# A change to a kernel

A Trainium2 kernel in Tile. Each change is traced through the code before it is run; then its result is given, and at the end why.

## The inputs

From the reference program:

~~~python
D_MODEL = 2048
BATCH = 1
SEQ = 256
DEPTH = 1
MIX_WIDTH = D_MODEL
ATTN_WIDTH = MIX_WIDTH // 2
CONV_WIDTH = MIX_WIDTH - ATTN_WIDTH
HEAD_DIM = 128
N_HEADS = ATTN_WIDTH // HEAD_DIM
CONV_GROUP = 128
N_CONV_GROUPS = CONV_WIDTH // CONV_GROUP
CONV_K = 3
IN_WIDTH = 3 * ATTN_WIDTH + 3 * CONV_WIDTH
MOBA_BLOCK = 256
MOBA_TOPK = 3
Q_CHUNK = 32
D_FF = 5632
FFN_CONV_K = 3
EPS = 1e-6
NEG_INF = -1e30
kernel_name = "hybrid_moba_shortconv_convffn_block"
_drawn_inputs = setup_inputs
def setup_inputs(seed: int = 0) -> dict:
    key = jax.random.key(seed)
    ks = jax.random.split(key, 20)
    f32 = jnp.float32
    nrm = lambda k, shape, s: jax.random.normal(k, shape, f32) * s
    gain = lambda k, shape: 1.0 + 0.02 * jax.random.normal(k, shape, f32)
    return {
        "x": jax.random.normal(ks[0], (BATCH, SEQ, D_MODEL), f32),
        "c": jax.random.normal(ks[1], (BATCH, D_MODEL), f32),
        "w_ada": nrm(ks[2], (DEPTH, D_MODEL, 6 * D_MODEL), 0.5 * D_MODEL ** -0.5),
        "b_ada": nrm(ks[3], (DEPTH, 6 * D_MODEL), 0.02),
        "norm1_g": gain(ks[4], (DEPTH, D_MODEL)),
        "w_in": nrm(ks[5], (DEPTH, D_MODEL, IN_WIDTH), D_MODEL ** -0.5),
        "q_norm_g": gain(ks[6], (DEPTH, HEAD_DIM)),
        "k_norm_g": gain(ks[7], (DEPTH, HEAD_DIM)),
        "conv_w": nrm(ks[8], (DEPTH, CONV_K, CONV_WIDTH), CONV_K ** -0.5),
        "conv_b": nrm(ks[9], (DEPTH, CONV_WIDTH), 0.02),
        "attn_out_g": gain(ks[10], (DEPTH, ATTN_WIDTH)),
        "conv_out_g": gain(ks[11], (DEPTH, CONV_WIDTH)),
        "w_out": nrm(ks[12], (DEPTH, MIX_WIDTH, D_MODEL), MIX_WIDTH ** -0.5),
        "norm2_g": gain(ks[13], (DEPTH, D_MODEL)),
        "w_ffn_up": nrm(ks[14], (DEPTH, D_MODEL, 2 * D_FF), D_MODEL ** -0.5),
        "ffn_conv_w": nrm(ks[15], (DEPTH, FFN_CONV_K, 2 * D_FF), FFN_CONV_K ** -0.5),
        "ffn_conv_b": nrm(ks[16], (DEPTH, 2 * D_FF), 0.02),
        "w_ffn_down": nrm(ks[17], (DEPTH, D_FF, D_MODEL), D_FF ** -0.5),
    }
def setup_inputs(seed=0):
    import zlib
    import numpy as np
    out = dict(_drawn_inputs(seed))
    spreads = {}
    factors = {'norm1_g': 7.366,
     'q_norm_g': 8.0,
     'k_norm_g': 8.0,
     'conv_b': 8.0,
     'attn_out_g': 8.0,
     'conv_out_g': 8.0,
     'norm2_g': 8.0,
     'ffn_conv_b': 8.0}
    for name, (base, spread) in spreads.items():
        noise = np.random.default_rng([zlib.crc32(name.encode()), seed]).standard_normal(out[name].shape)
        drawn = base * np.exp(spread * noise) if base else spread * noise
        out[name] = __import__('jax').numpy.asarray(drawn.astype(out[name].dtype))
    for name, factor in factors.items():
        out[name] = (out[name] * factor).astype(out[name].dtype)
    return out
~~~

## The kernel

This version passes the check below. Parts that the changes do not touch are left out, as marked.

~~~python
from contextlib import ExitStack
import concourse.bass as bass
import concourse.tile as tile
from concourse import mybir
from concourse.masks import make_identity
from concourse._compat import with_exitstack
F32 = mybir.dt.float32
F32R = mybir.dt.float32r
AF = mybir.ActivationFunctionType
ALU = mybir.AluOpType
AX = mybir.AxisListType
P = 128
D = 2048
S = 256
NK = D // P
ATT = 1024
HD = 128
NH = 8
DFF = 5632
EPS = 1e-6
SCALE = HD ** -0.5
NEG = -1e30
SH1, SC1, G1, SH2, SC2, G2 = range(6)
CFG = {'ada': [[0, 8, False, 10, 14], [0, 4, False, 3, 7], [1, 4, False, 0, 7], [1, 12, True, 23, 4],
         [4, 0, True, 13, 15], [4, 4, True, 52, 3], [0, 12, False, 25, 9], [2, 0, True, 40, 4],
         [3, 0, True, 44, 0], [3, 8, True, 31, 3], [4, 8, True, 56, 6], [1, 8, False, 14, 9],
         [3, 4, True, 39, 3], [2, 12, False, 48, 4], [4, 12, False, 55, 6], [2, 8, True, 46, 2],
         [2, 4, True, 48, 4], [5, 12, True, 116, 9], [5, 8, False, 110, 10], [5, 4, False, 102, 8],
         [5, 0, False, 89, 15], [3, 12, True, 35, 5]],
 'bufs': [47, 10, 5, 3],
 'order': ['k0', 'q0', 'k1', 'q1', 'v1', 'v0', 'c0', 'x0', 'g0', 'c1', 'x1', 'g1'],
 'segs': [8, 5, 5, 4],
 'heads': [41, 42, 41, 43, 42, 44, 46, 46],
 'head_steps': [1, 1, 2, 3, 4],
 'conv': [[1, 2, 2, 3, 3, 3, 4, 6], [0, 1, 3, 3, 2, 3, 3, 4]],
 'qk': [[1, 2], [1, 1]],
# ... lines 37 to 80 left out
 'h_act': False,
# ... lines 82 to 89 left out
):
    nc = tc.nc
    mm = nc.tensor.matmul
    act = nc.scalar.activation
    V = nc.vector
    const = ctx.enter_context(tc.tile_pool(name="const", bufs=1))
    sb = ctx.enter_context(tc.tile_pool(name="sb", bufs=1))
    ps = ctx.enter_context(tc.tile_pool(name="ps", bufs=1, space=bass.MemoryType.PSUM))
    ctx.enter_context(tc.manual_schedule())
    def bank(name):
        return ps.tile([P, 512], F32, tag="b", bufs=8, name=name)
    def t2k(name, dt=F32):
        return sb.tile([P, 512], dt, tag="t2k", bufs=N_T2K, name=name)
    def t1k(name, dt=F32):
        return sb.tile([P, 256], dt, tag="t1k", bufs=N_T1K, name=name)
    def small(n, name):
        return sb.tile([P, n], F32, tag="small", bufs=16, name=name, padded_shape=[P, 32])
    N_T2K, N_T1K, N_RAW, N_HL = CFG["bufs"]
    def rows(name, srcs):
        n = sum(r for _, r in srcs)
        t = const.tile([n, P], F32, name=name)
        at = 0
        for src, r in srcs:
            nc.scalar.dma_start(t[at:at + r, :], src.rearrange("(r p) -> r p", p=P))
            at += r
        return t, n
    vc, _ = rows("vc", [(c[0], 16)])
    ident = const.tile([P, P], F32, name="ident")
    make_identity(nc, ident)
    ones = const.tile([P, P], F32, name="ones")
    nc.vector.memset(ones, 1.0)
    c32 = const.tile([P, P], F32, name="c32")
    nc.vector.memset(c32, 1.0 / 32.0)
    mask = const.tile([P, 384], F32, name="mask")
# ... lines 124 to 128 left out
    def to_cols(v, n, name):
        p = bank("pv_" + name)
        nc.tensor.transpose(p[:, :n], v[:n, :], ident[:n, :n])
        t = const.tile([P, n], F32, name=name)
        V.tensor_copy(t, p[:, :n])
        return t
    def rsqrt_a(ss, n, scale):
        m, t = small(n, "rsm"), small(n, "rst")
        V.tensor_scalar(m, ss, scale, EPS, op0=ALU.mult, op1=ALU.add)
        act(t, m, AF.Sqrt)
        return m, t
    def rsqrt_b(r, m, t):
        V.reciprocal(out=r, in_=t)
        V.scalar_tensor_tensor(out=t, in0=r, scalar=-0.5, in1=r, op0=ALU.mult, op1=ALU.mult)
        V.tensor_tensor(out=t, in0=t, in1=m, op=ALU.mult)
        V.scalar_tensor_tensor(out=r, in0=t, scalar=1.5, in1=r, op0=ALU.add, op1=ALU.mult)
    def rsqrt(r, ss, n, scale):
        rsqrt_b(r, *rsqrt_a(ss, n, scale))
    pending, ready = [], []
    def want(issue):
        pending.append(issue)
    def load_next():
        if pending:
            t = sb.tile([P, 4, 512], F32, tag="raw", bufs=N_RAW, name="raw")
            pending.pop(0)(t)
            ready.append(t)
    def take():
        t = ready.pop(0)
        return t
    def w_load(w, k0, nk, cols):
        def issue(t):
            if len(cols) == 1:
                a, n = cols[0]
                nc.sync.dma_start(
                    t[:, :nk, :n], w[0, k0 * P:(k0 + nk) * P, a:a + n].rearrange("(k p) f -> p k f", p=P))
            else:
                at = 0
                for a, n in cols:
                    nc.sync.dma_start(
                        t[:, :nk, at:at + n],
                        w[0, k0 * P:(k0 + nk) * P, a:a + n].rearrange("(k p) f -> p k f", p=P))
                    at += n
        return issue
    splits, halfway = [], []
    def split_hi(nk):
        t = take()
        hi = sb.tile([P, 4, 512], F32R, tag="hi", bufs=N_HL, name="hi")
        act(hi[:, :nk], t[:, :nk], AF.Copy)
        halfway.append((t, hi, nk))
    def split_lo():
        t, hi, nk = halfway.pop(0)
        lo = sb.tile([P, 4, 512], F32R, tag="lo", bufs=N_HL, name="lo")
        V.tensor_tensor(out=lo[:, :nk], in0=t[:, :nk], in1=hi[:, :nk].bitcast(F32), op=ALU.subtract)
        splits.append((hi, lo))
        load_next()
    csil = const.tile([P, NK], F32, name="csil")
    crep = const.tile([P, NK, 32], F32, name="crep")
    A1 = const.tile([P, NK], F32, name="A1")
    B1 = const.tile([P, NK], F32, name="B1")
    A2 = const.tile([P, NK], F32, name="A2")
    B2 = const.tile([P, NK], F32, name="B2")
    class Ada:
        def __init__(self, part, c0, pe, n=512):
            self.part, self.c0, self.pe, self.n = part, c0, pe, n
            self.rows = 2048 // n
            self.tiles = NK // self.rows
            self.nch = n // P
            self.acc = None
        def want(self, r):
            a = self.part * D + self.c0 * P
            k0 = r * self.rows
            def issue(t):
                nc.sync.dma_start(self.view(t), w_ada[0, k0 * P:(k0 + self.rows) * P, a:a + self.n]
                                  .rearrange("(k p) f -> p k f", p=P))
            return issue
        def view(self, t):
            return t.rearrange("p a b -> p (a b)").rearrange("p (k f) -> p k f", f=self.n)
        def consume(self, r):
            t = self.view(take())
            if r == self.tiles - 1 and self.gate():
                self.bias = t2k(f"gb{self.part}_{self.c0}")
                a = self.part * D + self.c0 * P
                nc.sync.dma_start(self.bias[0:1, :], b_ada[0:1, a:a + self.n])
            if self.pe:
                if r == 0:
                    self.acc = bank(f"ada{self.part}_{self.c0}")[:, :self.n]
                for j in range(self.rows):
                    q = 32 * (j % 4)
                    mm(self.acc[q:q + 32, :], crep[:, self.rows * r + j, :], t[:, j, :],
                       start=(r == 0 and j < 4), stop=(r == self.tiles - 1 and j >= self.rows - 4),
                       tile_position=(0, q))
            else:
                if r == 0:
                    self.acc = t2k(f"ada{self.part}_{self.c0}")[:, :self.n]
                for j in range(self.rows):
                    i = self.rows * r + j
                    if i == 0:
                        V.tensor_scalar(self.acc, t[:, j, :], csil[:, i:i + 1], None, op0=ALU.mult)
                    else:
                        V.scalar_tensor_tensor(out=self.acc, in0=t[:, j, :], scalar=csil[:, i:i + 1],
                                               in1=self.acc, op0=ALU.mult, op1=ALU.add)
            load_next()
        def gate(self):
            return self.part in (G1, G2)
        def evac(self):
            if self.pe:
                ev = t2k(f"adae{self.part}_{self.c0}")[:, :self.n]
                act(ev, self.acc, AF.Copy)
                self.acc = ev
            if self.gate():
                a, r = self.acc[0:1, :], self.bias[0:1, :]
                V.scalar_tensor_tensor(out=a, in0=r, scalar=32.0 if self.pe else 1.0, in1=a,
                                       op0=ALU.mult, op1=ALU.add)
        def cols(self):
            m = self.nch
            p = bank(f"adac{self.part}_{self.c0}")
            for k in range(m):
                nc.tensor.transpose(p[:, k * P:(k + 1) * P], self.acc[:, k * P:(k + 1) * P], ident)
            z = small(4, "adaz")[:, :m]
            if self.pe:
                V.tensor_reduce(out=z, in_=p[:, :self.n].rearrange("p (k j r) -> p k j r", j=4, r=32)[:, :, :, 0],
                                axis=AX.X, op=ALU.add)
            else:
                for k in range(m):
                    act(self.acc[:, k * P:(k + 1) * P], p[:, k * P:(k + 1) * P], AF.Copy,
                        accum_out=z[:, k:k + 1])
            done.add((self.part, self.c0))
            b = bcol[:, self.part * NK + self.c0:self.part * NK + self.c0 + m]
            s = slice(self.c0, self.c0 + m)
            if self.part in (SH1, SH2):
                V.tensor_tensor(out=(B1 if self.part == SH1 else B2)[:, s], in0=z, in1=b, op=ALU.add)
            else:
                A, g = (A1, g1n) if self.part == SC1 else (A2, g2n)
                V.scalar_tensor_tensor(out=z, in0=z, scalar=1.0, in1=b, op0=ALU.add, op1=ALU.add)
                V.tensor_tensor(out=A[:, s], in0=z, in1=g[:, s], op=ALU.mult)
        def spread(self):
            p = bank(f"adab{self.part}_{self.c0}")
            mm(p, c32 if self.pe else ones, self.acc, start=True, stop=True)
            act(self.acc, p, AF.Copy)
            gB[self.part, self.c0 // 4] = self.acc
    gB = {}
    slots, tasks, extra = [], {}, {}
    def at(i, f, *a):
        tasks.setdefault(i, []).append((CFG["cls"].get(f.__name__, 0), f, a))
    done = set()
    hT = {}
    pacc = {}
    mainp = {}
    QK = ["q0", "k0", "v0", "q1", "k1", "v1"]
    CV = ["c0", "x0", "g0", "c1", "x1", "g1"]
    COL = {"q0": 0, "q1": 1, "k0": 2, "k1": 3, "v0": 4, "v1": 5, "g0": 6, "g1": 7, "c0": 8, "c1": 9,
           "x0": 10, "x1": 11}
    ORDER = CFG["order"]
    SLICES = [(0, 4), (4, 8), (8, 12), (12, 16)]
    def halves(v):
        return v[:, :256], v[:, 256:]
    def mm_tok(key, hi, lo, kts, nk, first, last, by_t=False):
        if first:
            mainp[key] = [bank(f"m{key}{t}") for t in range(2)]
        order = [(k, t) for t in range(2) for k in range(nk)] if by_t else [(k, t) for k in range(nk) for t in range(2)]
        for k, t in order:
            o = mainp[key][t]
            a, b = (v[:, t * P:(t + 1) * P] for v in kts[k])
            mm(o, a, hi[:, k], start=(first and k == 0), stop=False)
            mm(o, a, lo[:, k], start=False, stop=False)
            mm(o, b, hi[:, k], start=False, stop=(last and k == nk - 1))
    def evac_in(f, si):
        for t in range(2):
            p = mainp[f, si][t]
            if si == len(SLICES) - 1:
                done.add(f)
            if si == 0:
                pacc[f, t] = t2k(f"pa_{f}{t}")
                act(pacc[f, t], p, AF.Copy)
            else:
                V.tensor_tensor(out=pacc[f, t], in0=p, in1=pacc[f, t], op=ALU.add)
    in_last = {}
    for si, (ka, kb) in enumerate(SLICES):
        for f in ORDER:
            n = 4 if kb - ka == 4 else 3
            for k in range(ka, kb, n):
                first, last = k == ka, k + n == kb
                def go(hi, lo, f=f, si=si, k=k, n=n, first=first, last=last):
                    mm_tok((f, si), hi, lo, [halves(hT[k + j]) for j in range(n)], n, first, last)
                slots.append((w_load(w_in, k, n, [(COL[f] * 512, 512)]), n, go))
            at(len(slots), evac_in, f, si)
            if si == len(SLICES) - 1:
                in_last[f] = len(slots)
    N_IN = len(slots)
    mixT = {}
    x1, x1T = {}, {}
    ss2 = const.tile([P, 4, 2], F32, name="ss2")
    rAC = {}
    def load_x():
        for t in range(2):
            for f in range(4):
                x1[t, f] = t2k(f"x1_{t}{f}")
                nc.sync.dma_start(x1[t, f], x[0, t * P:(t + 1) * P, f * 512:(f + 1) * 512])
    def evac_a(f):
        done.add("ea")
        for t in range(2):
            y = t2k(f"y{f}{t}")
            V.scalar_tensor_tensor(out=y, in0=mainp["A", f][t], scalar=rAC["A"][:, t:t + 1], in1=gB[G1, f],
                                   op0=ALU.mult, op1=ALU.mult)
            V.tensor_tensor(out=x1[t, f], in0=y, in1=x1[t, f], op=ALU.add)
    def evac_c(f):
        assert "ea" in done and "part" in done
        done.add(f"ev{f}")
        for t in range(2):
            y = t2k(f"z{f}{t}")
            V.scalar_tensor_tensor(out=y, in0=mainp["C", f][t], scalar=rAC["C"][:, t:t + 1], in1=gB[G1, f],
                                   op0=ALU.mult, op1=ALU.mult)
            V.tensor_tensor(out=x1[t, f], in0=y, in1=x1[t, f], op=ALU.add)
    ya = {}
    def hold_a(f):
        for t in range(2):
            ya[t, f] = t2k(f"y{f}{t}")
            act(ya[t, f], mainp["A", f][t], AF.Copy, scale=rAC["A"][:, t:t + 1])
    def evac_out(f):
        done.add(f"ev{f}")
        for t in range(2):
            y = ya[t, f]
            V.scalar_tensor_tensor(out=y, in0=mainp["C", f][t], scalar=rAC["C"][:, t:t + 1], in1=y,
                                   op0=ALU.mult, op1=ALU.add)
            V.tensor_tensor(out=y, in0=y, in1=gB[G1, f], op=ALU.mult)
            V.tensor_tensor(out=x1[t, f], in0=y, in1=x1[t, f], op=ALU.add)
    def sq_out(f):
        assert f"ev{f}" in done
        done.add(f"sq{f}")
        for t in range(2):
            act(t2k("x1s"), x1[t, f], AF.Square, accum_out=ss2[:, f, t:t + 1])
# ... lines 360 to 370 left out
    def ss_part():
        assert {"sq0", "sq1", "sq2"} <= done
        done.add("part")
        V.tensor_reduce(out=ss2[:, 3], in_=ss2[:, :3].rearrange("p f t -> p t f"), axis=AX.X, op=ALU.add)
        V.tensor_scalar(ss2[:, 3], ss2[:, 3], 1.0 / D, EPS, op0=ALU.mult, op1=ALU.add)
        act(small(2, "pre"), ss2[:, 3], AF.Sqrt)
    seq = [(g, part, k) for part, k0 in (("A", 0), ("C", 8)) for k in (k0, k0 + 4) for g in (0, 1)]
    seq += [(g, part, k) for g in (2, 3) for part, k0 in (("A", 0), ("C", 8)) for k in (k0, k0 + 4)]
    for n, (f, part, k) in enumerate(seq):
        def go(hi, lo, part=part, f=f, k=k, tf=n == len(seq) - 1):
            mm_tok((part, f), hi, lo, [halves(mixT[k + j]) for j in range(4)], 4, k % 8 == 0, k % 8 == 4, tf)
        slots.append((w_load(w_out, k, 4, [(f * 512, 512)]), 4, go))
# ... lines 383 to 392 left out
    N_OUT = len(slots)
    h2T, gT, zp = {}, {}, {}
    def norm2():
        assert {"tr0", "tr1", "tr2", "tr3"} <= done
        assert all((part, c) in done for part in (SC2, SH2) for c in (0, 4, 8, 12))
        m, q, r = small(2, "n2m"), small(2, "n2q"), small(2, "n2r")
        for t in range(2):
            act(t2k("x1s"), x1[t, 3], AF.Square, accum_out=q[:, t:t + 1])
        V.scalar_tensor_tensor(out=m, in0=q, scalar=1.0 / D, in1=ss2[:, 3], op0=ALU.mult, op1=ALU.add)
        act(q, m, AF.Sqrt)
        rsqrt_b(r, m, q)
        d = t1k("n2d")
        for t in range(2):
            V.tensor_scalar(d[:, t * P:(t + 1) * P], ident, r[:, t:t + 1], None, op0=ALU.mult)
        p = bank("n2b")
        mm(p[:, :256], ones, d, start=True, stop=True)
        h2_chunks(range(16), p[:, :256])
    def h2_chunks(ks, rB):
        ts = {}
        for n in range(len(ks) + 1):
# ... lines 413 to 458 left out
    def up_gate(grp):
        g, u = uy.pop(grp)
        V.tensor_tensor(out=g, in0=g, in1=u, op=ALU.mult)
        hi, lo = t2k(f"gh{grp}", F32R), t2k(f"gl{grp}", F32R)
        act(hi, g, AF.Copy)
        V.tensor_tensor(out=lo, in0=g, in1=hi.bitcast(F32), op=ALU.subtract)
        for j in range(2):
            gT[2 * grp + j] = (hi[:, j * 256:(j + 1) * 256], lo[:, j * 256:(j + 1) * 256])
# ... lines 467 to 482 left out
    def gate_down(f):
        assert f"ed{len(SEGS) - 2}{f}" in done
        done.add(f"gd{f}")
        for t in range(2):
            V.tensor_tensor(out=dacc[t, f], in0=dacc[t, f], in1=gB[G2, f], op=ALU.mult)
            V.tensor_tensor(out=x1[t, f], in0=dacc[t, f], in1=x1[t, f], op=ALU.add)
# ... lines 489 to 492 left out
    for seg, (ga, gb_) in enumerate(SEGS):
        for ks in ((0, 16),):
            for grp in range(ga, gb_):
                for k in range(ks[0], ks[1], 4):
                    def go(hi, lo, grp=grp, k=k, ks=ks):
                        if k == ks[0]:
                            zp[grp] = [bank(f"z{grp}_{ft}") for ft in range(4)]
                        order = [(j, ft) for ft in range(4) for j in range(4)]
                        if grp == 0:
                            order.sort()
                        for j, ft in order:
                            xt = h2T[k + j]
                            first, last = k + j == ks[0], k + j == ks[1] - 1
                            o = zp[grp][ft]
                            wh, wl = hi[:, j, ft * P:(ft + 1) * P], lo[:, j, ft * P:(ft + 1) * P]
                            if last:
                                mm(o[:, :256], wl, xt[:, :256], start=False, stop=False)
                            mm(o, wh, xt, start=first, stop=last)
                            if not last:
                                mm(o[:, :256], wl, xt[:, :256], start=False, stop=False)
# ... lines 513 to 516 left out
        ka, kb = 2 * ga, 2 * gb_
# ... lines 518 to 529 left out
        for f, k, n in parts:
            def go(hi, lo, seg=seg, f=f, k=k, n=n, ka=ka, kb=kb):
                last = k + n == kb
                mm_tok(("D", seg, f), hi, lo, [gT[k + j] for j in range(n)], n, k == ka, last,
                       last and seg == len(SEGS) - 1)
            slots.append((w_load(w_down, k, n, [(f * 512, 512)]), n, go))
            if k + n == kb:
                at(len(slots), evac_down, seg, f)
    def spread_loads(g, a, span):
        for r in range(g.tiles):
            s = a + r * span // g.tiles
            extra.setdefault(s, []).append((g, r))
        at(s + 1, g.evac)
        at(s + 2, g.spread if g.part in (G1, G2) else g.cols)
        if g.part == SH1:
            at(s + 3, h_chunks, range(g.c0, g.c0 + g.nch))
    ada_init = [Ada(SC1, 0, True), Ada(SH1, 0, True)]
    def h_chunks(ks):
        assert (SC1, ks[0]) in done and (SH1, ks[0]) in done
        ts = {}
        for n in range(len(ks) + 1):
            if n < len(ks):
                k = ks[n]
                xt = xnT[k // 2][:, (k % 2) * 256:(k % 2) * 256 + 256]
                t = ts[k] = t1k("hf")
                if CFG["h_act"]:
                    act(t, xt, AF.Identity, scale=A1[:, k:k + 1], bias=B1[:, k:k + 1])
                else:
                    V.tensor_scalar(t, xt, A1[:, k:k + 1], B1[:, k:k + 1], op0=ALU.mult, op1=ALU.add)
                hT[k] = t2k(f"h{k}", F32R)
                act(hT[k][:, :256], t, AF.Copy)
            if n:
                k = ks[n - 1]
                V.tensor_tensor(out=hT[k][:, 256:], in0=ts[k], in1=hT[k][:, :256].bitcast(F32), op=ALU.subtract)
    for part, c0, pe, a, span in CFG["ada"]:
        spread_loads(Ada(part, c0, pe), a, span)
    ssq = const.tile([P, 32], F32, name="ssq")
    rqk = const.tile([P, 32], F32, name="rqk")
    ssA = const.tile([P, 2], F32, name="ssA")
    def col(which, t, h):
        return (h // 4) * 16 + (0 if which == "q" else 8) + t * 4 + h % 4
    def qk_stat(f):
        which, half = f[0], int(f[1])
        done.add(f + "s")
        assert f in done
        for t in range(2):
            y = t2k("sqj")
            for j in range(4):
                i = col(which, t, 4 * half + j)
                act(y[:, j * P:(j + 1) * P], pacc[f, t][:, j * P:(j + 1) * P], AF.Square,
                    accum_out=ssq[:, i:i + 1])
    def qk_rs(half):
        return ssq[:, 16 * half:16 * half + 16], rqk[:, 16 * half:16 * half + 16]
    rs = {}
    def qk_root(half):
        assert f"q{half}s" in done and f"k{half}s" in done
        rs[half] = rsqrt_a(qk_rs(half)[0], 16, 1.0 / HD)
    def qk_norm(half):
        rsqrt_b(qk_rs(half)[1], *rs[half])
        done.add(f"qk{half}")
        for w in "qk":
            for t in range(2):
                i = col(w, t, 4 * half)
                p3 = pacc[f"{w}{half}", t].rearrange("p (h d) -> p h d", d=HD)
                V.tensor_tensor(out=p3, in0=p3, in1=rqk[:, i:i + 4].unsqueeze(2).to_broadcast([P, 4, HD]),
                                op=ALU.mult)
    att = {}
    def att_t(h):
        assert f"qk{h // 4}" in done
        p = bank(f"at{h}")
        for i, w in enumerate("qk"):
            for t in range(2):
                nc.tensor.transpose(p[:, i * 256 + t * P:i * 256 + (t + 1) * P],
                                    pacc[f"{w}{h // 4}", t][:, (h % 4) * P:(h % 4 + 1) * P], ident)
        qT, kT = t1k("qT"), t1k("kT")
        act(qT, p[:, :256], AF.Copy, scale=gq)
        act(kT, p[:, 256:], AF.Copy, scale=gk)
        att[h] = [qT, kT]
# ... lines 608 to 613 left out
        V.tensor_tensor(out=s, in0=p[:, :384], in1=mask, op=ALU.add)
        m, z = small(2, "m"), small(2, "z")
        V.reduce_max(out=m[:, 0:1], in_=s[:, :128], axis=AX.X)
        V.reduce_max(out=m[:, 1:2], in_=s[:, 128:], axis=AX.X)
# ... lines 618 to 620 left out
        att[h] = s, z
    def att_n(h):
        s, z = att[h]
        r = small(2, "r")
        V.reciprocal(out=r, in_=z)
        V.tensor_scalar(s[:, :128], s[:, :128], r[:, 0:1], None, op0=ALU.mult)
        V.tensor_scalar(s[:, 128:], s[:, 128:], r[:, 1:2], None, op0=ALU.mult)
        att[h] = s
    def att_p(h):
        s = att[h]
        p = bank(f"ap{h}")
        for j in range(3):
            nc.tensor.transpose(p[:, j * P:(j + 1) * P], s[:, j * P:(j + 1) * P], ident)
        pt = t2k("pt")[:, :384]
        act(pt, p[:, :384], AF.Copy)
        att[h] = pt
    def mix_tile(k, src, gcol):
        mixT[k] = t2k(f"mix{k}", F32R)
        q, y = t1k("sq"), t1k("my")
        act(y, src, AF.Copy, scale=gcol)
        act(mixT[k][:, :256], y, AF.Copy)
        act(q, src, AF.Square)
        V.tensor_tensor(out=mixT[k][:, 256:], in0=y, in1=mixT[k][:, :256].bitcast(F32), op=ALU.subtract)
        return q
    def att_o(h):
        assert f"v{h // 4}" in done
        pt = att[h]
        p = bank(f"ao{h}")
        v = [pacc[f"v{h // 4}", t][:, (h % 4) * P:(h % 4 + 1) * P] for t in range(2)]
        mm(p[:, :256], v[0], pt[:, :256], start=True, stop=False)
        mm(p[:, 128:256], v[1], pt[:, 256:], start=False, stop=True)
        att[h] = (p, mix_tile(h, p[:, :256], gA[:, h:h + 1]))
    def att_q(h):
        p, q = att.pop(h)
        done.add(f"ss{h}")
        for t in range(2):
            mm(p[:, 256 + t:257 + t], q[:, t * P:(t + 1) * P], ones[:, 0:1], start=True, stop=True)
        assert h == 0 or "ss0" in done
        if h == 0:
            V.tensor_copy(ssA, p[:, 256:258])
        else:
            V.tensor_tensor(out=ssA, in0=p[:, 256:258], in1=ssA, op=ALU.add)
    def out_norm(w, s):
        assert all(f"ss{h}" in done for h in range(8)) if w == "A" else {"cq0", "cq1"} <= done
        r = const.tile([P, 2], F32, name="r" + w)
        rsqrt(r, s, 2, 1.0 / ATT)
        rAC[w] = r
    for half in range(2):
        for w in "qk":
            at(in_last[f"{w}{half}"], qk_stat, f"{w}{half}")
        at(in_last[f"k{half}"] + CFG["qk"][half][0], qk_root, half)
        at(in_last[f"k{half}"] + CFG["qk"][half][1], qk_norm, half)
        for j in range(4):
            h = 4 * half + j
            for i, f in zip([0] + CFG["head_steps"], (att_t, att_s, att_n, att_p, att_o, att_q)):
                at(CFG["heads"][h] + i, f, h)
    at(CFG["norms"][0], out_norm, "A", ssA)
    ssC = const.tile([P, 2], F32, name="ssC")
    cv, cq = {}, {}
    def conv_p(half):
        assert f"c{half}" in done and f"x{half}" in done
        done.add(f"p{half}")
        for t in range(2):
            a, b = pacc[f"c{half}", t], pacc[f"x{half}", t]
            V.tensor_tensor(out=a, in0=a, in1=b, op=ALU.mult)
    def tr_tok(f, h):
        p = bank(f"tr{f}{h}")
        for k in range(2):
            for t in range(2):
                nc.tensor.transpose(p[:, k * 256 + t * P:k * 256 + (t + 1) * P],
                                    pacc[f, t][:, (2 * h + k) * P:(2 * h + k + 1) * P], ident)
        return p
# ... lines 693 to 706 left out
    def conv_g(half, h):
        assert f"g{half}" in done
        done.add(f"gm{half}{h}")
        p = tr_tok(f"g{half}", h)
        for k in range(2):
            y = cv[4 * half + 2 * h + k]
            V.tensor_tensor(out=y, in0=p[:, k * 256:(k + 1) * 256], in1=y, op=ALU.mult)
    def conv_m(half, h):
        assert f"gm{half}{h}" in done
        for k in range(2):
            i = 4 * half + 2 * h + k
            cq[i] = mix_tile(8 + i, cv.pop(i), gC[:, i:i + 1])
    def conv_q(half):
        done.add(f"cq{half}")
        assert "cq0" in done
        p = bank(f"cq{half}")
        for j in range(4):
            q = cq.pop(4 * half + j)
            for t in range(2):
                mm(p[:, t * 4 + j:t * 4 + j + 1], q[:, t * P:(t + 1) * P], ones[:, 0:1], start=True, stop=True)
        r = small(2, "cqs")
        V.tensor_reduce(out=r, in_=p[:, :8].rearrange("p (t j) -> p t j", t=2), axis=AX.X, op=ALU.add)
        if half == 0:
            V.tensor_copy(ssC, r)
        else:
            V.tensor_tensor(out=ssC, in0=r, in1=ssC, op=ALU.add)
    for half in range(2):
# ... lines 734 to 745 left out
    LA = CFG["la"]
    consume = []
    steps = [("a", g, r) for g in ada_init for r in range(g.tiles)]
    consume += steps[:-1] + [("w", 0), steps[-1], ("w", 1)]
    for i in range(len(slots)):
        if i + LA < len(slots):
            consume.append(("w", i + LA))
        consume += [("a", g, r) for g, r in extra.get(i, [])]
    for e in consume:
        want(slots[e[1]][0] if e[0] == "w" else e[1].want(e[2]))
    load_next()
    load_next()
    xr = []
    for t in range(2):
        r = sb.tile([P, 4, 512], F32, tag="hi", bufs=N_HL, name="xr").rearrange("p a b -> p (a b)")
        nc.sync.dma_start(r, x[0, t * P:(t + 1) * P, :])
        xr.append(r)
    for _ in range(N_RAW - 2):
        load_next()
    ccol = to_cols(vc, 16, "ccol")
    act(csil, ccol, AF.Silu)
    v1, n1 = rows("v1", [(norm1_g[0], 16), (norm2_g[0], 16), (conv_w[0, 0], 8), (conv_w[0, 1], 8),
                         (conv_w[0, 2], 8), (conv_b[0], 8), (attn_out_g[0], 8), (conv_out_g[0], 8),
                         (q_norm_g[0], 1), (k_norm_g[0], 1)])
    v2, n2 = rows("v2", [(b_ada[0], 96)])
    V.tensor_copy(crep, csil.unsqueeze(2).to_broadcast([P, NK, 32]))
    for _, g, r in steps[:4]:
        g.consume(r)
    v1c = to_cols(v1, n1, "v1c")
    bcol = to_cols(v2, n2, "bcol")
    g1n, g2n = v1c[:, 0:16], v1c[:, 16:32]
    cw = [v1c[:, 32 + 8 * k:40 + 8 * k] for k in range(3)]
    cb, gA, gC = v1c[:, 56:64], v1c[:, 64:72], v1c[:, 72:80]
    gq, gk = v1c[:, 80:81], v1c[:, 81:82]
    s = small(8, "n1s")
    junk = [t2k("j1") for _ in range(4)]
    for t in range(2):
# ... lines 783 to 785 left out
    V.tensor_reduce(out=s2, in_=s.rearrange("p (t j) -> p t j", t=2), axis=AX.X, op=ALU.add)
    r1 = small(2, "n1r")
    rsqrt(r1, s2, 2, 1.0 / D)
    for t in range(2):
        V.tensor_scalar(xr[t], xr[t], r1[:, t:t + 1], None, op0=ALU.mult)
    for _, g, r in steps[4:6]:
        g.consume(r)
    xnT = {}
    for j in range(8):
        p = bank(f"xn{j}")
        for k in range(2):
            for t in range(2):
                nc.tensor.transpose(p[:, k * 256 + t * P:k * 256 + (t + 1) * P],
                                    xr[t][:, (2 * j + k) * P:(2 * j + k + 1) * P], ident)
        xnT[j] = t2k(f"xnT{j}")
        act(xnT[j], p, AF.Copy)
    for _, g, r in steps[6:-1]:
        g.consume(r)
    split_hi(slots[0][1])
    split_lo()
    steps[-1][1].consume(steps[-1][2])
    for g in ada_init:
        g.evac()
    for g in ada_init:
        g.cols()
    h_chunks(range(4))
    split_hi(slots[1][1])
    split_lo()
    vf = [rows(f"vf{k}", [(src, 88)])[0] for k, src in
          enumerate((fcw[0, 0], fcw[0, 1], fcw[0, 2], fcb[0]))]
    fcols = []
    def ffn_cols():
        for k, v in enumerate(vf):
            fcols.append(to_cols(v, 88, f"fc{k}"))
# ... lines 820 to 836 left out
        hi, lo = splits.pop(0)
# ... lines 838 to 841 left out
        for _, f, a in sorted(tasks[i], key=lambda e: e[0]):
            f(*a)
_INS = ['x', 'c', 'w_ada', 'b_ada', 'norm1_g', 'w_in', 'q_norm_g', 'k_norm_g', 'conv_w', 'conv_b',
        'attn_out_g', 'conv_out_g', 'w_out', 'norm2_g', 'w_ffn_up', 'ffn_conv_w', 'ffn_conv_b',
        'w_ffn_down']
_OUTS = [((1, 256, 2048), 'float32')]
def kernel(**inputs):
# ... lines 849 to 855 left out
    for name in _INS:
        a = _np.ascontiguousarray(inputs[name])
        arrays[f"in_{name}_dram"] = a
        args.append(nc.dram_tensor(f"in_{name}_dram", a.shape, _mybir.dt.from_np(a.dtype), kind="ExternalInput").ap())
    for i, (shape, dtype) in enumerate(_OUTS):
        dt = _mybir.dt.from_np(_np.dtype(dtype))
        args.append(nc.dram_tensor(f"out_{i}_dram", shape, dt, kind="ExternalOutput").ap())
# ... lines 863 to 868 left out
~~~

## The check

Each version is built for the chip and then run in the instruction-level simulator with its race detector on. The run must end, and the outputs must be finite and agree with the reference within bounds. A version can fail by a data race, a semaphore race, a deadlock, NaN or inf, wrong values, a read of memory that it has not written, or a refusal by the build. The simulator fills memory that was never written with NaN and refuses most reads of bytes that still belong to an earlier tile. Tile gives a tile its slot at its first write; tiles of one tag take their slots in the order in which the code first writes them, while other ready work may be reordered; a deadlock over slots is found when the kernel is built. The race detector takes semaphore waits and drains, with what follows from them, as order. Queue order serves between TensorE's matmuls and transposes, except in the row-tile case below; on another engine it does not order a compute instruction's write after an earlier compute instruction's read, whatever the distance. It also counts as data races, when nothing orders them, two engines on one PSUM bank and 32-partition quadrant, reads included; two matmuls from different row tiles of one tiling mode into one bank and quadrant; and two Pool instructions in which different Q7 cores both read or both write the same 16 partitions, the cores being counted from each operand's start partition. A wait on an engine's compute instruction covers its earlier compute instructions. Most reads of SBUF or PSUM bytes last written under another tensor's name are refused, padding included.

## Change 1, to the kernel above

~~~diff
--- before.py
+++ after.py
@@ -21,19 +21,19 @@
 SCALE = HD ** -0.5
 NEG = -1e30
 SH1, SC1, G1, SH2, SC2, G2 = range(6)
-CFG = {'ada': [[0, 8, False, 10, 14], [0, 4, False, 3, 7], [1, 4, False, 0, 7], [1, 12, True, 23, 4],
-         [4, 0, True, 13, 15], [4, 4, True, 52, 3], [0, 12, False, 25, 9], [2, 0, True, 40, 4],
-         [3, 0, True, 44, 0], [3, 8, True, 31, 3], [4, 8, True, 56, 6], [1, 8, False, 14, 9],
-         [3, 4, True, 39, 3], [2, 12, False, 48, 4], [4, 12, False, 55, 6], [2, 8, True, 46, 2],
-         [2, 4, True, 48, 4], [5, 12, True, 116, 9], [5, 8, False, 110, 10], [5, 4, False, 102, 8],
-         [5, 0, False, 89, 15], [3, 12, True, 35, 5]],
- 'bufs': [47, 10, 5, 3],
+CFG = {'ada': [[1, 2, 256, True, 0, 2], [0, 2, 256, True, 2, 2], [1, 4, 512, False, 3, 6], [0, 4, 512, True, 4, 6],
+         [1, 8, 1024, False, 9, 11], [0, 8, 512, True, 11, 6], [0, 12, 512, True, 14, 6],
+         [2, 0, 1024, False, 22, 14], [2, 8, 1024, False, 30, 18], [4, 0, 1024, False, 37, 18],
+         [3, 0, 1024, False, 44, 16], [4, 8, 512, True, 46, 6], [4, 12, 512, True, 50, 6], [3, 8, 512, True, 52, 6],
+         [3, 12, 512, True, 54, 6], [5, 0, 1024, False, 90, 16], [5, 8, 1024, False, 100, 16]],
+ 'bufs': [39, 10, 5, 3, 4],
  'order': ['k0', 'q0', 'k1', 'q1', 'v1', 'v0', 'c0', 'x0', 'g0', 'c1', 'x1', 'g1'],
+ 'pairs': ['k', 'q', 'v', 'c', 'x', 'g'],
  'segs': [8, 5, 5, 4],
- 'heads': [41, 42, 41, 43, 42, 44, 46, 46],
+ 'heads': [36, 37, 38, 39, 40, 41, 42, 43],
  'head_steps': [1, 1, 2, 3, 4],
  'conv': [[1, 2, 2, 3, 3, 3, 4, 6], [0, 1, 3, 3, 2, 3, 3, 4]],
- 'qk': [[1, 2], [1, 1]],
+ 'qk': [[1, 1], [1, 1]],
  'norms': [51, 55],
  'x1': 44,
  'fcols': 12,
@@ -78,7 +78,8 @@
          'qk_root': 0,
          'evac_out': 0},
  'la': 2,
- 'h_act': False,
+ 'h_act': True,
+ 'h_lag': 1,
  'hi_late': [2, 3, 7, 9, 14, 16, 22, 35, 36, 39, 45, 55, 58, 74, 79, 84, 85, 86, 89, 92, 106, 109, 113, 120,
              121, 137, 139, 145, 148, 149, 155, 165, 169, 187, 188, 199]}
 @with_exitstack
@@ -104,7 +105,9 @@
         return sb.tile([P, 256], dt, tag="t1k", bufs=N_T1K, name=name)
     def small(n, name):
         return sb.tile([P, n], F32, tag="small", bufs=16, name=name, padded_shape=[P, 32])
-    N_T2K, N_T1K, N_RAW, N_HL = CFG["bufs"]
+    def t4k(name):
+        return sb.tile([P, 1024], F32, tag="t4k", bufs=N_T4K, name=name)
+    N_T2K, N_T1K, N_RAW, N_HL, N_T4K = CFG["bufs"]
     def rows(name, srcs):
         n = sum(r for _, r in srcs)
         t = const.tile([n, P], F32, name=name)
@@ -188,8 +191,8 @@
     A2 = const.tile([P, NK], F32, name="A2")
     B2 = const.tile([P, NK], F32, name="B2")
     class Ada:
-        def __init__(self, part, c0, pe, n=512):
-            self.part, self.c0, self.pe, self.n = part, c0, pe, n
+        def __init__(self, part, c0, n, pe):
+            self.part, self.c0, self.n, self.pe = part, c0, n, pe
             self.rows = 2048 // n
             self.tiles = NK // self.rows
             self.nch = n // P
@@ -206,27 +209,27 @@
         def consume(self, r):
             t = self.view(take())
             if r == self.tiles - 1 and self.gate():
-                self.bias = t2k(f"gb{self.part}_{self.c0}")
                 a = self.part * D + self.c0 * P
-                nc.sync.dma_start(self.bias[0:1, :], b_ada[0:1, a:a + self.n])
-            if self.pe:
-                if r == 0:
-                    self.acc = bank(f"ada{self.part}_{self.c0}")[:, :self.n]
-                for j in range(self.rows):
+                self.bias = []
+                for i in range(0, self.n, 512):
+                    b = t2k(f"gb{self.part}_{self.c0}")
+                    nc.sync.dma_start(b[0:1, :], b_ada[0:1, a + i:a + i + 512])
+                    self.bias.append(b)
+            if r == 0:
+                what = f"ada{self.part}_{self.c0}"
+                self.acc = (bank(what) if self.pe else t4k(what) if self.n > 512 else t2k(what))[:, :self.n]
+            for j in range(self.rows):
+                i = self.rows * r + j
+                if self.pe:
                     q = 32 * (j % 4)
-                    mm(self.acc[q:q + 32, :], crep[:, self.rows * r + j, :], t[:, j, :],
+                    mm(self.acc[q:q + 32, :], crep[:, i, :], t[:, j, :],
                        start=(r == 0 and j < 4), stop=(r == self.tiles - 1 and j >= self.rows - 4),
                        tile_position=(0, q))
-            else:
-                if r == 0:
-                    self.acc = t2k(f"ada{self.part}_{self.c0}")[:, :self.n]
-                for j in range(self.rows):
-                    i = self.rows * r + j
-                    if i == 0:
-                        V.tensor_scalar(self.acc, t[:, j, :], csil[:, i:i + 1], None, op0=ALU.mult)
-                    else:
-                        V.scalar_tensor_tensor(out=self.acc, in0=t[:, j, :], scalar=csil[:, i:i + 1],
-                                               in1=self.acc, op0=ALU.mult, op1=ALU.add)
+                elif i == 0:
+                    V.tensor_scalar(self.acc, t[:, j, :], csil[:, i:i + 1], None, op0=ALU.mult)
+                else:
+                    V.scalar_tensor_tensor(out=self.acc, in0=t[:, j, :], scalar=csil[:, i:i + 1],
+                                           in1=self.acc, op0=ALU.mult, op1=ALU.add)
             load_next()
         def gate(self):
             return self.part in (G1, G2)
@@ -236,23 +239,27 @@
                 act(ev, self.acc, AF.Copy)
                 self.acc = ev
             if self.gate():
-                a, r = self.acc[0:1, :], self.bias[0:1, :]
-                V.scalar_tensor_tensor(out=a, in0=r, scalar=32.0 if self.pe else 1.0, in1=a,
-                                       op0=ALU.mult, op1=ALU.add)
+                for i, b in enumerate(self.bias):
+                    a = self.acc[0:1, i * 512:(i + 1) * 512]
+                    V.scalar_tensor_tensor(out=a, in0=b[0:1, :], scalar=32.0 if self.pe else 1.0, in1=a,
+                                           op0=ALU.mult, op1=ALU.add)
         def cols(self):
             m = self.nch
-            p = bank(f"adac{self.part}_{self.c0}")
-            for k in range(m):
-                nc.tensor.transpose(p[:, k * P:(k + 1) * P], self.acc[:, k * P:(k + 1) * P], ident)
-            z = small(4, "adaz")[:, :m]
-            if self.pe:
-                V.tensor_reduce(out=z, in_=p[:, :self.n].rearrange("p (k j r) -> p k j r", j=4, r=32)[:, :, :, 0],
-                                axis=AX.X, op=ALU.add)
-            else:
-                for k in range(m):
-                    act(self.acc[:, k * P:(k + 1) * P], p[:, k * P:(k + 1) * P], AF.Copy,
-                        accum_out=z[:, k:k + 1])
-            done.add((self.part, self.c0))
+            z = small(8, "adaz")[:, :m]
+            for h in range(0, m, 4):
+                n = min(4, m - h)
+                p = bank(f"adac{self.part}_{self.c0}")
+                for k in range(n):
+                    nc.tensor.transpose(p[:, k * P:(k + 1) * P], self.acc[:, (h + k) * P:(h + k + 1) * P], ident)
+                if self.pe:
+                    V.tensor_reduce(out=z[:, h:h + n],
+                                    in_=p[:, :n * P].rearrange("p (k j r) -> p k j r", j=4, r=32)[:, :, :, 0],
+                                    axis=AX.X, op=ALU.add)
+                else:
+                    for k in range(n):
+                        act(self.acc[:, (h + k) * P:(h + k + 1) * P], p[:, k * P:(k + 1) * P], AF.Copy,
+                            accum_out=z[:, h + k:h + k + 1])
+            done.update((self.part, self.c0 + k) for k in range(m))
             b = bcol[:, self.part * NK + self.c0:self.part * NK + self.c0 + m]
             s = slice(self.c0, self.c0 + m)
             if self.part in (SH1, SH2):
@@ -262,10 +269,12 @@
                 V.scalar_tensor_tensor(out=z, in0=z, scalar=1.0, in1=b, op0=ALU.add, op1=ALU.add)
                 V.tensor_tensor(out=A[:, s], in0=z, in1=g[:, s], op=ALU.mult)
         def spread(self):
-            p = bank(f"adab{self.part}_{self.c0}")
-            mm(p, c32 if self.pe else ones, self.acc, start=True, stop=True)
-            act(self.acc, p, AF.Copy)
-            gB[self.part, self.c0 // 4] = self.acc
+            for i in range(0, self.n, 512):
+                p = bank(f"adab{self.part}_{self.c0}")
+                a = self.acc[:, i:i + 512]
+                mm(p, c32 if self.pe else ones, a, start=True, stop=True)
+                act(a, p, AF.Copy)
+                gB[self.part, self.c0 // 4 + i // 512] = a
     gB = {}
     slots, tasks, extra = [], {}, {}
     def at(i, f, *a):
@@ -279,7 +288,7 @@
     COL = {"q0": 0, "q1": 1, "k0": 2, "k1": 3, "v0": 4, "v1": 5, "g0": 6, "g1": 7, "c0": 8, "c1": 9,
            "x0": 10, "x1": 11}
     ORDER = CFG["order"]
-    SLICES = [(0, 4), (4, 8), (8, 12), (12, 16)]
+    SLICES = [(0, 2), (2, 4), (4, 8), (8, 16)]
     def halves(v):
         return v[:, :256], v[:, 256:]
     def mm_tok(key, hi, lo, kts, nk, first, last, by_t=False):
@@ -303,14 +312,29 @@
             else:
                 V.tensor_tensor(out=pacc[f, t], in0=p, in1=pacc[f, t], op=ALU.add)
     in_last = {}
+    def pair_load(k, f):
+        def issue(t):
+            nc.sync.dma_start(t.rearrange("p (k h) f -> p k (h f)", k=2),
+                              w_in[0, k * P:(k + 2) * P, COL[f] * 512:COL[f] * 512 + 1024]
+                              .rearrange("(k p) f -> p k f", p=P))
+        return issue
     for si, (ka, kb) in enumerate(SLICES):
+        if kb - ka == 2:
+            for w in CFG["pairs"]:
+                def go(hi, lo, w=w, si=si, ka=ka):
+                    for h in range(2):
+                        mm_tok((f"{w}{h}", si), hi[:, h::2], lo[:, h::2], [halves(hT[ka + j]) for j in range(2)], 2,
+                               True, True)
+                slots.append((pair_load(ka, w + "0"), 4, go))
+                for h in range(2):
+                    at(len(slots), evac_in, f"{w}{h}", si)
+            continue
         for f in ORDER:
-            n = 4 if kb - ka == 4 else 3
-            for k in range(ka, kb, n):
-                first, last = k == ka, k + n == kb
-                def go(hi, lo, f=f, si=si, k=k, n=n, first=first, last=last):
-                    mm_tok((f, si), hi, lo, [halves(hT[k + j]) for j in range(n)], n, first, last)
-                slots.append((w_load(w_in, k, n, [(COL[f] * 512, 512)]), n, go))
+            for k in range(ka, kb, 4):
+                first, last = k == ka, k + 4 == kb
+                def go(hi, lo, f=f, si=si, k=k, first=first, last=last):
+                    mm_tok((f, si), hi, lo, [halves(hT[k + j]) for j in range(4)], 4, first, last)
+                slots.append((w_load(w_in, k, 4, [(COL[f] * 512, 512)]), 4, go))
             at(len(slots), evac_in, f, si)
             if si == len(SLICES) - 1:
                 in_last[f] = len(slots)
@@ -394,7 +418,7 @@
     h2T, gT, zp = {}, {}, {}
     def norm2():
         assert {"tr0", "tr1", "tr2", "tr3"} <= done
-        assert all((part, c) in done for part in (SC2, SH2) for c in (0, 4, 8, 12))
+        assert all((part, c) in done for part in (SC2, SH2) for c in range(16))
         m, q, r = small(2, "n2m"), small(2, "n2q"), small(2, "n2r")
         for t in range(2):
             act(t2k("x1s"), x1[t, 3], AF.Square, accum_out=q[:, t:t + 1])
@@ -535,17 +559,17 @@
             slots.append((w_load(w_down, k, n, [(f * 512, 512)]), n, go))
             if k + n == kb:
                 at(len(slots), evac_down, seg, f)
+    ready_at = {}
     def spread_loads(g, a, span):
         for r in range(g.tiles):
             s = a + r * span // g.tiles
             extra.setdefault(s, []).append((g, r))
         at(s + 1, g.evac)
-        at(s + 2, g.spread if g.part in (G1, G2) else g.cols)
-        if g.part == SH1:
-            at(s + 3, h_chunks, range(g.c0, g.c0 + g.nch))
-    ada_init = [Ada(SC1, 0, True), Ada(SH1, 0, True)]
+        at(s + 2, g.spread if g.gate() else g.cols)
+        ready_at.update({(g.part, g.c0 + k): s + 2 for k in range(g.nch)})
+    ada_init = [Ada(SC1, 0, 256, True), Ada(SH1, 0, 256, True)]
     def h_chunks(ks):
-        assert (SC1, ks[0]) in done and (SH1, ks[0]) in done
+        assert all((part, k) in done for k in ks for part in (SC1, SH1))
         ts = {}
         for n in range(len(ks) + 1):
             if n < len(ks):
@@ -561,8 +585,13 @@
             if n:
                 k = ks[n - 1]
                 V.tensor_tensor(out=hT[k][:, 256:], in0=ts[k], in1=hT[k][:, :256].bitcast(F32), op=ALU.subtract)
-    for part, c0, pe, a, span in CFG["ada"]:
-        spread_loads(Ada(part, c0, pe), a, span)
+    for part, c0, n, pe, a, span in CFG["ada"]:
+        spread_loads(Ada(part, c0, n, pe), a, span)
+    by_slot = {}
+    for k in range(2, NK):
+        by_slot.setdefault(max(ready_at[SC1, k], ready_at[SH1, k]) + CFG["h_lag"], []).append(k)
+    for i, ks in by_slot.items():
+        at(i, h_chunks, ks)
     ssq = const.tile([P, 32], F32, name="ssq")
     rqk = const.tile([P, 32], F32, name="rqk")
     ssA = const.tile([P, 2], F32, name="ssA")
@@ -594,6 +623,7 @@
                 V.tensor_tensor(out=p3, in0=p3, in1=rqk[:, i:i + 4].unsqueeze(2).to_broadcast([P, 4, HD]),
                                 op=ALU.mult)
     att = {}
+    ssC = const.tile([P, 2], F32, name="ssC")
     def att_t(h):
         assert f"qk{h // 4}" in done
         p = bank(f"at{h}")
@@ -650,16 +680,22 @@
         mm(p[:, :256], v[0], pt[:, :256], start=True, stop=False)
         mm(p[:, 128:256], v[1], pt[:, 256:], start=False, stop=True)
         att[h] = (p, mix_tile(h, p[:, :256], gA[:, h:h + 1]))
+    sums = {}
+    def add_square(w, q, first, last):
+        if first:
+            sums[w] = q
+            return
+        V.tensor_tensor(out=sums[w], in0=sums[w], in1=q, op=ALU.add)
+        if last:
+            p = bank("ss" + w)
+            for t in range(2):
+                mm(p[:, t:t + 1], sums[w][:, t * P:(t + 1) * P], ones[:, 0:1], start=True, stop=True)
+            V.tensor_copy(ssA if w == "A" else ssC, p[:, :2])
     def att_q(h):
-        p, q = att.pop(h)
+        _, q = att.pop(h)
         done.add(f"ss{h}")
-        for t in range(2):
-            mm(p[:, 256 + t:257 + t], q[:, t * P:(t + 1) * P], ones[:, 0:1], start=True, stop=True)
-        assert h == 0 or "ss0" in done
-        if h == 0:
-            V.tensor_copy(ssA, p[:, 256:258])
-        else:
-            V.tensor_tensor(out=ssA, in0=p[:, 256:258], in1=ssA, op=ALU.add)
+        add_square("A", q, len([1 for g in range(8) if f"ss{g}" in done]) == 1,
+                   all(f"ss{g}" in done for g in range(8)))
     def out_norm(w, s):
         assert all(f"ss{h}" in done for h in range(8)) if w == "A" else {"cq0", "cq1"} <= done
         r = const.tile([P, 2], F32, name="r" + w)
@@ -668,14 +704,14 @@
     for half in range(2):
         for w in "qk":
             at(in_last[f"{w}{half}"], qk_stat, f"{w}{half}")
-        at(in_last[f"k{half}"] + CFG["qk"][half][0], qk_root, half)
-        at(in_last[f"k{half}"] + CFG["qk"][half][1], qk_norm, half)
+        i = max(in_last[f"{w}{half}"] for w in "qk")
+        at(i + CFG["qk"][half][0], qk_root, half)
+        at(i + CFG["qk"][half][1], qk_norm, half)
         for j in range(4):
             h = 4 * half + j
             for i, f in zip([0] + CFG["head_steps"], (att_t, att_s, att_n, att_p, att_o, att_q)):
                 at(CFG["heads"][h] + i, f, h)
     at(CFG["norms"][0], out_norm, "A", ssA)
-    ssC = const.tile([P, 2], F32, name="ssC")
     cv, cq = {}, {}
     def conv_p(half):
         assert f"c{half}" in done and f"x{half}" in done
@@ -718,18 +754,8 @@
             cq[i] = mix_tile(8 + i, cv.pop(i), gC[:, i:i + 1])
     def conv_q(half):
         done.add(f"cq{half}")
-        assert "cq0" in done
-        p = bank(f"cq{half}")
         for j in range(4):
-            q = cq.pop(4 * half + j)
-            for t in range(2):
-                mm(p[:, t * 4 + j:t * 4 + j + 1], q[:, t * P:(t + 1) * P], ones[:, 0:1], start=True, stop=True)
-        r = small(2, "cqs")
-        V.tensor_reduce(out=r, in_=p[:, :8].rearrange("p (t j) -> p t j", t=2), axis=AX.X, op=ALU.add)
-        if half == 0:
-            V.tensor_copy(ssC, r)
-        else:
-            V.tensor_tensor(out=ssC, in0=r, in1=ssC, op=ALU.add)
+            add_square("C", cq.pop(4 * half + j), half == 0 and j == 0, half == 1 and j == 3)
     for half in range(2):
         xl, gl = in_last[f"x{half}"], in_last[f"g{half}"]
         o = CFG["conv"][half]
@@ -746,21 +772,19 @@
     LA = CFG["la"]
     consume = []
     steps = [("a", g, r) for g in ada_init for r in range(g.tiles)]
-    consume += steps[:-1] + [("w", 0), steps[-1], ("w", 1)]
+    consume += steps[:2] + [("w", 0)] + steps[2:] + [("w", 1)]
     for i in range(len(slots)):
         if i + LA < len(slots):
             consume.append(("w", i + LA))
         consume += [("a", g, r) for g, r in extra.get(i, [])]
     for e in consume:
         want(slots[e[1]][0] if e[0] == "w" else e[1].want(e[2]))
-    load_next()
-    load_next()
     xr = []
     for t in range(2):
         r = sb.tile([P, 4, 512], F32, tag="hi", bufs=N_HL, name="xr").rearrange("p a b -> p (a b)")
         nc.sync.dma_start(r, x[0, t * P:(t + 1) * P, :])
         xr.append(r)
-    for _ in range(N_RAW - 2):
+    for _ in range(N_RAW):
         load_next()
     ccol = to_cols(vc, 16, "ccol")
     act(csil, ccol, AF.Silu)
@@ -769,14 +793,6 @@
                          (q_norm_g[0], 1), (k_norm_g[0], 1)])
     v2, n2 = rows("v2", [(b_ada[0], 96)])
     V.tensor_copy(crep, csil.unsqueeze(2).to_broadcast([P, NK, 32]))
-    for _, g, r in steps[:4]:
-        g.consume(r)
-    v1c = to_cols(v1, n1, "v1c")
-    bcol = to_cols(v2, n2, "bcol")
-    g1n, g2n = v1c[:, 0:16], v1c[:, 16:32]
-    cw = [v1c[:, 32 + 8 * k:40 + 8 * k] for k in range(3)]
-    cb, gA, gC = v1c[:, 56:64], v1c[:, 64:72], v1c[:, 72:80]
-    gq, gk = v1c[:, 80:81], v1c[:, 81:82]
     s = small(8, "n1s")
     junk = [t2k("j1") for _ in range(4)]
     for t in range(2):
@@ -788,27 +804,36 @@
     rsqrt(r1, s2, 2, 1.0 / D)
     for t in range(2):
         V.tensor_scalar(xr[t], xr[t], r1[:, t:t + 1], None, op0=ALU.mult)
-    for _, g, r in steps[4:6]:
+    for _, g, r in steps[:2]:
         g.consume(r)
+    v1c = to_cols(v1, n1, "v1c")
+    bcol = to_cols(v2, n2, "bcol")
+    g1n, g2n = v1c[:, 0:16], v1c[:, 16:32]
+    cw = [v1c[:, 32 + 8 * k:40 + 8 * k] for k in range(3)]
+    cb, gA, gC = v1c[:, 56:64], v1c[:, 64:72], v1c[:, 72:80]
+    gq, gk = v1c[:, 80:81], v1c[:, 81:82]
     xnT = {}
-    for j in range(8):
-        p = bank(f"xn{j}")
-        for k in range(2):
-            for t in range(2):
-                nc.tensor.transpose(p[:, k * 256 + t * P:k * 256 + (t + 1) * P],
-                                    xr[t][:, (2 * j + k) * P:(2 * j + k + 1) * P], ident)
-        xnT[j] = t2k(f"xnT{j}")
-        act(xnT[j], p, AF.Copy)
-    for _, g, r in steps[6:-1]:
+    def xn_cols(js):
+        for j in js:
+            p = bank(f"xn{j}")
+            for k in range(2):
+                for t in range(2):
+                    nc.tensor.transpose(p[:, k * 256 + t * P:k * 256 + (t + 1) * P],
+                                        xr[t][:, (2 * j + k) * P:(2 * j + k + 1) * P], ident)
+            xnT[j] = t2k(f"xnT{j}")
+            act(xnT[j], p, AF.Copy)
+    xn_cols([0])
+    ada_init[0].evac()
+    split_hi(slots[0][1])
+    xn_cols([1, 2])
+    ada_init[0].cols()
+    split_lo()
+    for _, g, r in steps[2:]:
         g.consume(r)
-    split_hi(slots[0][1])
-    split_lo()
-    steps[-1][1].consume(steps[-1][2])
-    for g in ada_init:
-        g.evac()
-    for g in ada_init:
-        g.cols()
-    h_chunks(range(4))
+    ada_init[1].evac()
+    ada_init[1].cols()
+    h_chunks(range(2))
+    xn_cols(range(3, 8))
     split_hi(slots[1][1])
     split_lo()
     vf = [rows(f"vf{k}", [(src, 88)])[0] for k, src in
~~~

### Trace

1. Hunks in order.
- `CFG`: new `ada` list (part, c0, n, pe, a, span); `bufs` goes from `[47, 10, 5, 3]` to `[39, 10, 5, 3, 4]`; new `pairs`; new `heads`, `qk`, `h_act`, `h_lag`. `segs` stays `[8, 5, 5, 4]`.
- New `t4k` tag, [P,1024] with 4 buffers.
- `Ada`: widths 256, 512 and 1024; bias in pieces; `cols` and `spread` loop over 512-column pieces, one bank each.
- `SLICES` becomes (0,2), (2,4), (4,8), (8,16), with `pair_load` and paired matmuls.
- `norm2` and `h_chunks` asserts widened; `ready_at` and `by_slot` place `h_chunks`.
- `add_square` replaces the matmul per head or conv tile with a running sum in t1k.
- Prologue: consume order, loads, `xn_cols` split in three.

2. Space. Before: 47·2 + 10·1 + 5·8 + 6·8 KiB = 192 KiB. After: 39·2 + 4·4 + 10 + 40 + 48 = 192 KiB. `small` and the consts keep their sizes, so no new space refusal.

3. Does the raw order match? Width 256 gives `rows` 8 and `tiles` 2, so `steps` has 4 entries. The wanted order is a0r0, a0r1, w0, a1r0, a1r1, w1. The takes are `steps[:2]`, `split_hi(slots[0][1])`, `steps[2:]`, `split_hi(slots[1][1])`: the same order. `xr` holds two of the three `hi` buffers and slot 0 takes the third. Slot 1's `hi` comes after `xn_cols(range(3, 8))`, the last reader of `xr`. Closed.

4. Pair indexing. The load writes `p (k h) f -> p k (h f)` with k=2, so row 2k+h holds K-tile k, half h. `hi[:, h::2]` picks rows 0,2 or 1,3. `COL` has each 0/1 pair adjacent (q 0,1; k 2,3; c 8,9; x 10,11), so 1024 columns cover both. Slot count: 6+6+12+24 = 48, the old total. Each pair slot opens four banks, released by `evac_in`, which needs no further bank; a late accumulator bank can wait for that copy without a cycle.

5. Are the hT tiles in time? SC1 k=2,3: loads at slots 0,1, `cols` at 3. SH1 k=2,3: loads at 2,3, `cols` at 5. `h_chunks` for 2,3 is therefore at 6, and slot 6 is the first to read `hT[2]`. This works if tasks of slot i precede its matmuls; the loop lines that decide it are left out. k=4..7: ready 9 and 10, tasks at 11, slice at 12. k=8..15: ready 20, tasks at 21, slice at 24. The middle and last trips are safe either way.

6. Ada arithmetic. Width 1024 gives `rows` 2 and 8 tiles; `view` is [P,2,1024]. In `cols`, h=0 and h=4 each transpose four columns into their own bank, and `z` is `small(8)`. With `pe` the width is at most 512, so the 2 KiB bank suffices. At width 256 the j=0..3 matmuls start four distinct quadrants and j=4..7 accumulate. The column-tile positions are (0, q), one row tile, so no row-tile conflict. `spread` reads the accumulator on TensorE and then writes it by ACT, an order Tile records.

7. Sums. `add_square("A", ...)` keeps head 0's t1k tile from slot 40 to 47. The other squares are read by the adds and freed. Conv holds at most four squares and one sum. Tiles whose release depends on a later t1k tile stay well below ten even if conv's own tiles are t1k. `ssC` is defined before use. The last call copies the two sums from PSUM columns written by matmuls. Closed.

8. `h_act` True: ACT Identity with [P,1] scale and bias, which the Trainium skill's ScalarE page allows as pointer operands.

9. t4k lifetimes. SC1 c0=8 starts at 9 and has its `cols` at 20; G1 c0=0 starts at 22, G1 c0=8 at 30, SC2 at 37, SH2 at 44: four buffers. The G2 pair starts at 90 and 100, after the G1 tiles and the column accumulators are done. No cycle visible.

10. t2k early. After slot 6: 24 `pacc`, 6 `xnT`, 2 `hT`, an accumulator or two: about 34. At slot 11: 24 + 2 + 6 plus up to four `hT`, about 36. At slot 21: 24 + 4 + 4, plus eight `hT` less the `xnT` tiles freed, about 37. These fit in 39.

11. t2k in the FFN: does 39 suffice there? N_OUT = 48+16 = 64. Segment 0 covers groups 0..7, slots 64..95, before its down slots. `up_gate` takes `hi, lo = t2k(...), t2k(...)` per group and stores slices in `gT[2 * grp + j]`. Eight groups make 16 tiles. Down slots for each f run k from 0 to 15 over all of `gT`, so group 0's tiles are needed again for the last f, and group 7's must exist before the first f completes. All 16 are live together.

12. `h2T[k]` is used 512 wide, `mm(o, wh, xt, ...)` with `xt[:, :256]` as its high half, for 16 values of k. Groups 8..21 reread every one. The creating lines in `h2_chunks` are left out. A 512-column tile in the printed allocators means t2k, and a const home would need 32 KiB beyond the 192 KiB plus consts in about 208. That makes 16 more.

13. `x1[t, f] = t2k(...)` gives 8 more, updated in place and read by `gate_down` late in the FFN. Total: 16 + 16 + 8 = 40. At `up_gate(7)` the product `g` is also live until `lo` is computed, making 41.

14. Does 47 in the passing code agree? There the need at `up_gate(7)` was 41 plus the G2 accumulator begun at slot 89, 42. Later `dacc` tiles can wait for the last f's matmuls, which free `gT` and need no t2k tile. So 47 passes. The move to t4k relieves this phase of only one accumulator at group 7, while the pool lost eight.

15. Can reordering rescue 39? The blocked tile is group 7's `hi` or `lo`. Freeing `gT` needs all down matmuls of segment 0, which read group 7. Freeing `h2T` needs segment 1..3 groups, whose own t2k tiles are first written after group 7's. Freeing `x1` needs the final `gate_down`. Every release depends on the blocked allocation: a cycle over slots.

16. Weighing. The prologue, pairing, wide Ada and sums close. The t2k shortage in segment 0 holds on every schedule and is found when the kernel is built. The open points are the unseen home of `h2T`, any spill of `x1` in unprinted lines, and slot 6's task order. The forecast is a deadlock over t2k slots.

Verdict before the run: it deadlocks (chance of passing: 24 in 100).

### Result

The version deadlocked.

~~~text
DeadlockException: Deadlock detected!
Tile ub7_5454 (needed by I-5457, InstActivation from kernel.py::456) is waiting for a slot of tag 't2k' of pool 'sb' (bufs=39); all of that tag's slots are held by gh0_4264, gh1_4454, gh2_4642, gh3_4834, gh4_5023, gh5_5217, gh6_5411, gl0_4265, gl1_4455, gl2_4643, gl3_4835, gl4_5024, gl5_5218, gl6_5412, h2_0_3877, h2_10_3926, h2_11_3931, h2_12_3936, h2_13_3941, h2_14_3946, h2_15_3951, h2_1_3881, h2_2_3886, h2_3_3891, h2_4_3896, h2_5_3901, h2_6_3906, h2_7_3911, h2_8_3916, h2_9_3921, ub7_5453, x1_00_2652, x1_01_2654, x1_02_2656, x1_03_2658, x1_10_2660, x1_11_2662, x1_12_2664, x1_13_2666.
Tile raw_5465 (needed by I-5466, InstDMACopy from kernel.py::165) is waiting for a slot of tag 'raw' (without tag= or offset=, a tile's tag is its name) of pool 'sb' (bufs=5); all of that tag's slots are held by raw_5311, raw_5332, raw_5370, raw_5406, raw_5417.
If the tiles on a line above must be live at the same time, raise bufs= for their tag or give some of them another tag.
  line 888, in kernel: with _tile.TileContext(nc) as tc:
~~~

## Trying a fix

Steps 11 to 15 found it: the message's 39 `t2k` holders are 14 `gh`/`gl`, 16 `h2`, 8 `x1` and `ub7_5453`; `ub7_5454` comes at least one allocation before step 15's. `bufs` cut 47 to 39 while `t4k` idles. A repair must use it, in segment 1 too.

~~~diff
--- before.py
+++ after.py
@@ -26,5 +26,5 @@
          [2, 0, 1024, False, 22, 14], [2, 8, 1024, False, 30, 18], [4, 0, 1024, False, 37, 18],
          [3, 0, 1024, False, 44, 16], [4, 8, 512, True, 46, 6], [4, 12, 512, True, 50, 6], [3, 8, 512, True, 52, 6],
-         [3, 12, 512, True, 54, 6], [5, 0, 1024, False, 90, 16], [5, 8, 1024, False, 100, 16]],
+         [3, 12, 512, True, 54, 6], [5, 0, 1024, False, 112, 8], [5, 8, 1024, False, 116, 8]],
  'bufs': [39, 10, 5, 3, 4],
  'order': ['k0', 'q0', 'k1', 'q1', 'v1', 'v0', 'c0', 'x0', 'g0', 'c1', 'x1', 'g1'],
@@ -106,6 +106,6 @@
     def small(n, name):
         return sb.tile([P, n], F32, tag="small", bufs=16, name=name, padded_shape=[P, 32])
-    def t4k(name):
-        return sb.tile([P, 1024], F32, tag="t4k", bufs=N_T4K, name=name)
+    def t4k(name, dt=F32):
+        return sb.tile([P, 1024], dt, tag="t4k", bufs=N_T4K, name=name)
     N_T2K, N_T1K, N_RAW, N_HL, N_T4K = CFG["bufs"]
     def rows(name, srcs):
@@ -484,5 +484,10 @@
         g, u = uy.pop(grp)
         V.tensor_tensor(out=g, in0=g, in1=u, op=ALU.mult)
-        hi, lo = t2k(f"gh{grp}", F32R), t2k(f"gl{grp}", F32R)
+        first = max(ga for ga, _ in SEGS if ga <= grp)
+        if grp - first < (2 if first else 4):
+            hl = t4k(f"gw{grp}", F32R)
+            hi, lo = hl[:, :512], hl[:, 512:]
+        else:
+            hi, lo = t2k(f"gh{grp}", F32R), t2k(f"gl{grp}", F32R)
         act(hi, g, AF.Copy)
         V.tensor_tensor(out=lo, in0=g, in1=hi.bitcast(F32), op=ALU.subtract)
~~~

Groups 0 to 3 use the four idle `t4k` slots; G2 starts at 112, after segment 0. That segment then holds 24 + 8 `t2k` tiles, leaving room for six of `dacc`. Later segments place two groups beside G2's two accumulators: 32 + 4 + 3 = 39, exactly full, as group 6 already was. SBUF size is unchanged. Unseen tasks might need one slot more, and races or wrong values could lie behind the deadlock; passing is more likely than not. Chance of passing: 66 in 100.

The patched version passed the check.

The pass confirms that 39 `t2k` slots suffice, so the patch cures the shortage. It gives up G2's earlier starts, 90 and 100. "while `t4k` idles" is too strong: G2's first accumulator takes a `t4k` slot at 90, before group 7's matmuls, slots 92 to 95, so three of the four were idle. "A repair must use it" is not shown. "one allocation before", the `dacc` counts and the end of segment 0 before slot 112 are guesses at left-out lines. No hunk was tested alone, and nothing was run on a chip.

## Why change 1 failed

The deciding rule, that a tile waits for a free slot of its tag and a cycle of such waits stops the build, comes from the message. The same FFN lines stood in the passing kernel, where `'bufs': [47, 10, 5, 3]` gave `t2k` eight more slots. Those 16 KiB went into the four `t4k` tiles, and without `offset=` the slots of one tag cannot serve another.

On a chip. The build stops while the instructions are being ordered, so no program exists and nothing reaches a chip.

The trace in hindsight. Steps 11 to 13 decided it.

Step 15 is false in "The blocked tile is group 7's `hi` or `lo`". The blocked tile is the second `ub7` tile, earlier in group 7.

Step 12 inferred the home of `h2T` from left-out lines, and the message confirms it. Step 14's need of 42 and its remark on `dacc`, and step 7's conv count, also rest on left-out lines and stay unsettled. The holder list settles the doubt about a spill of `x1`. The build got past slot 6, and the patched version, with that order unchanged, passed.

To carry over. When a change lowers the buffer count of a tag, recount the tiles of that tag that must be live together in every phase, including phases the change does not touch, and add the temporaries needed before any of them is freed.
